# A change to a kernel

A Trainium2 kernel in Tile. Each change is traced through the code before it is run; then its result is given, and at the end why.

## The inputs

From the reference program:

~~~python
D_MODEL = 1024
BATCH = 1
SEQ = 1024
DEPTH = 1
PLE_DIM = 256
N_HEADS = 8
N_KV = 2
HPG = N_HEADS // N_KV
HEAD_DIM = 64
ROT_DIM = HEAD_DIM // 4
ROPE_THETA = 500000.0
CMP_BLOCK = 32
CMP_STRIDE = 16
CMP_HIDDEN = 128
SEL_BLOCK = 64
SEL_TOPK = 16
WINDOW = 512
Q_BLOCK = 128
CONV_CH = 512
CONV_WIDTH = 31
FFN_DIM = 2816
FFN_CONV_WIDTH = 3
EPS = 1e-6
NEG = -1e30
FORCED_SCORE = 1e6
ATT_W = N_HEADS * HEAD_DIM
KV_W = N_KV * HEAD_DIM
IN_COLS = ATT_W + 6 * KV_W + 3 * N_HEADS + 2 * CONV_CH + 2 * D_MODEL
kernel_name = "hybrid_nsa_conformer_convffn_block"
_first_inputs = setup_inputs
_narrow_inputs = setup_inputs
~~~

The reference program's inputs, by name, type and shape:

~~~text
x: float32 [1, 1024, 1024]
p: float32 [1, 1, 1024, 256]
positions: int32 [1, 1024]
norm_mix_g: float32 [1, 1024]
w_in: float32 [1, 1024, 4376]
pe_k: float32 [1, 32, 64]
pe_v: float32 [1, 32, 64]
cmp_k_w1: float32 [1, 2048, 128]
cmp_k_w2: float32 [1, 128, 64]
cmp_v_w1: float32 [1, 2048, 128]
cmp_v_w2: float32 [1, 128, 64]
conv_dw_w: float32 [1, 31, 1, 512]
conv_dw_b: float32 [1, 512]
conv_ln_g: float32 [1, 512]
conv_ln_b: float32 [1, 512]
w_a: float32 [1, 512, 1024]
w_b: float32 [1, 512, 1024]
w_o: float32 [1, 1024, 1024]
norm_ffn_g: float32 [1, 1024]
w_up: float32 [1, 1024, 5632]
ffn_dw_w: float32 [1, 3, 1, 5632]
ffn_dw_b: float32 [1, 5632]
w_down: float32 [1, 2816, 1024]
norm_ple_g: float32 [1, 1024]
w_ple_gate: float32 [1, 1024, 1024]
w_ple_proj: float32 [1, 256, 1024]
norm_final_g: float32 [1024]
~~~

## The kernel

This version passes the check below. Parts that the changes do not touch are left out, as marked.

~~~python
from contextlib import ExitStack
import numpy as np
import concourse.bass as bass
import concourse.tile as tile
from concourse import mybir
from concourse._compat import with_exitstack
F32 = mybir.dt.float32
F32R = mybir.dt.float32r
BF16 = mybir.dt.bfloat16
I32 = mybir.dt.int32
AF = mybir.ActivationFunctionType
OP = mybir.AluOpType
AX = mybir.AxisListType
P = 128
T = 1024
D = 1024
KD = D // P
NCH = T // P
FFN = 2816
# ... lines 20 to 45 left out
def block_kernel(ctx, tc, xT, pT, pos, par_d, w_in, ck1, ck2, cv1, cv2, w_a, w_b, w_o, w_up, w_down,
                 w_pg, w_pp, outT):
    nc = tc.nc
    sb = ctx.enter_context(tc.tile_pool(name="sb", bufs=1))
    dr = ctx.enter_context(tc.tile_pool(name="dr", bufs=1, space=bass.MemoryType.DRAM))
    BUFS = {"sums": 3, "nm": 4, "rr": 3, "H": 4, "M": 4}
    count = [0]
    pools, where = {}, {}
    def open_pool(name, side=None, **bufs):
        pool = tc.tile_pool(name=name, bufs=1, side=side, reuse_waits="tile")
        pools[name] = pool, pool.__enter__(), bufs
        where.update({tag: pools[name][1] for tag in bufs})
        BUFS.update(bufs)
    def close_pool(*names):
        for name in names:
            pool, tiles, bufs = pools.pop(name)
            pool.__exit__(None, None, None)
            for tag in [tag for tag in bufs if where[tag] is tiles]:
                del where[tag]
# ... lines 65 to 74 stand in the diff
        if psum[0] is not None:
            psum[0].__exit__(None, None, None)
        psum[0] = tc.tile_pool(name="ps", bufs=1, space=bass.MemoryType.PSUM, reuse_waits="tile")
        psum[1] = psum[0].__enter__()
        PB.clear()
        PB.update(banks)
    def ps(tag, shape):
        count[0] += 1
        return psum[1].tile(shape, F32, name=f"ps{tag}_{count[0]}", tag="ps" + tag, bufs=PB[tag])
    conv_ps = tc.tile_pool(name="conv_ps", bufs=1, space=bass.MemoryType.PSUM, reuse_waits="tile")
    conv_banks = conv_ps.__enter__()
    psum_banks(A=2, PT=1, F=1)
    def f(ap):
        return ap.bitcast(F32)
    HALF = [slice(0, 512), slice(512, 1024)]
    def split_w(raw, shape, hi_tag="wh", lo_tag="wl", eng=nc.gpsimd):
        hi = t(hi_tag, shape, F32R)
        lo = t(lo_tag, shape, F32R)
        nc.scalar.activation(hi, raw, AF.Copy)
        eng.tensor_tensor(lo, raw, f(hi), op=OP.subtract)
        return hi, lo
    def load_w(src, shape, hi_tag="wh", lo_tag="wl", raw_tag="raw", eng=nc.gpsimd):
        raw = t(raw_tag, shape)
        nc.sync.dma_start(raw, src)
        return split_w(raw, shape, hi_tag, lo_tag, eng)
# ... lines 100 to 103 left out
    def product(pz, w, xh, xl, o=0):
        n = len(xh)
        for k in range(n):
            hi, lo = w[0][:, k, o:o + P], w[1][:, k, o:o + P]
            for s in HALF:
                nc.tensor.matmul(pz[:, s], hi, xh[k][:, s], start=k == 0, stop=False)
                nc.tensor.matmul(pz[:, s], hi, xl[k][:, s], start=False, stop=False)
            for s in HALF:
                nc.tensor.matmul(pz[:, s], lo, xh[k][:, s], start=False, stop=k == n - 1)
    def wcols(w, c0, n, k0=0, k1=KD):
        return w[k0 * P:k1 * P, c0:c0 + n].rearrange("(k p) c -> p k c", p=P)
    par = sb.tile([P, N_PAR], F32, name="par")
    nc.sync.dma_start(par, par_d)
    ident = sb.tile([P, P], F32, name="ident")
    nc.gpsimd.memset(ident, 0.0)
    nc.gpsimd.affine_select(out=ident, in_=ident, pattern=[[-1, P]], compare_op=OP.not_equal, fill=1.0,
# ... lines 120 to 126 stand in the diff
    nc.vector.memset(mhalf, -0.5)
    def rstd_part(sqs, c0, n, tag0="F", tag="PT"):
        cs, s = slice(c0, c0 + n), slice(c0 * P, (c0 + n) * P)
        pt = ps(tag0, [P, n])
        for c in range(n):
            for i, sq in enumerate(sqs):
                nc.tensor.matmul(pt[:, c:c + 1], sq[:, c * P:(c + 1) * P], ones, start=i == 0,
                                 stop=i + 1 == len(sqs))
        first = nc.vector.tensor_scalar(rT[:, cs], pt, 1.0 / D, EPS, op0=OP.mult, op1=OP.add)
        mark = nc.gpsimd.tensor_tensor(rT[:, cs], rT[:, cs], mhalf[:, cs], op=OP.pow)
        pr = ps(tag, [P, n * P])
        for c in range(n):
            nc.tensor.matmul(pr[:, c * P:(c + 1) * P], rT[:, c0 + c:c0 + c + 1].to_broadcast([P, P]), ident,
                             start=True, stop=True)
        return [first, mark, nc.scalar.activation(Rs[:, s], pr, AF.Copy)]
    def rstd(sq, *tags):
        return rstd_part([sq[0]], 0, 4, *tags) + rstd_part([sq[1]], 4, 4, *tags)
    def queued_after(*marks):
        st = ExitStack()
        for m in marks:
            st.enter_context(tc.issue_after(m.ins))
        return st
    def split_gain(j, src, goff, uh, ul):
        g = par[:, goff + j:goff + j + 1]
        hi = nc.scalar.activation(uh, src, AF.Copy, scale=g)
        return hi, nc.vector.scalar_tensor_tensor(ul, src, g, f(uh), op0=OP.mult, op1=OP.subtract)
    def add_sq_half(j, src, sq, hf, eng):
        if j == 0:
            nc.scalar.activation(sq[hf], src[:, HALF[hf]], AF.Square)
        else:
            s = t("PW", [P, 512])
            nc.scalar.activation(s, src[:, HALF[hf]], AF.Square)
            eng.tensor_tensor(sq[hf], sq[hf], s, op=OP.add)
    def new_sq():
        return [t("PW", [P, 512]) for _ in range(2)]
    def add_sq(j, src, sq, *engs):
        for hf in range(2):
            add_sq_half(j, src, sq, hf, engs[hf % len(engs)])
    uh, ul = [], []
    for k in range(KD):
        uh.append(t("U1" if k < 4 else "U2", [P, T], F32R))
        ul.append(t("U1" if k < 4 else "U2", [P, T], F32R))
    sq = new_sq()
    xts, split_marks = [], []
    w_first = load_w(wcols(w_in, C_GLU, P), [P, KD, P])
    for k in range(KD):
        xt = t("H" if k < 4 else "M", [P, T])
        for s in HALF if k < 2 else [slice(0, T)]:
            nc.sync.dma_start(xt[:, s], xT[k * P:(k + 1) * P, s])
            marks = split_gain(k, xt[:, s], O_GMIX, uh[k][:, s], ul[k][:, s])
        xts.append(xt)
        split_marks.append(marks)
        if k == 5:
            w_second = load_w(wcols(w_in, C_GLU + 512, P), [P, KD, P])
# ... lines 181 to 185 left out
    rTh = sb.tile([P, NCH], F32, name="rTh")
    nc.vector.tensor_scalar(rTh, rT, 0.5, None, op0=OP.mult)
    scr = t("Q", [P, T])
    msk = sb.tile([P, 6, P], BF16, name="msk")
# ... lines 190 to 200 left out
    cmask = sb.tile([P, 120], BF16, name="cmask")
    nc.vector.tensor_copy(cmask, cms)
    valid = sb.tile([P, 1], F32, name="valid")
# ... lines 204 to 207 left out
    posi = sb.tile([P, NP], I32, name="posi")
# ... lines 209 to 212 left out
    posf = sb.tile([P, NP], F32, name="posf")
    nc.vector.tensor_copy(posf, posi)
    tg = t("PW", [P, 256])
# ... lines 216 to 218 left out
    cosT = sb.tile([P, NP, 8], F32, name="cosT")
    sinT = sb.tile([P, NP, 8], F32, name="sinT")
# ... lines 221 to 236 left out
    def rope(v, cos, sin, shape, e=nc.vector):
        n = int(np.prod(shape[1:]))
        tm = t("PW", [P, 4, 64])
# ... lines 240 to 248 left out
        lo = (slice(None),) * (len(shape) - 1) + (slice(0, 8),)
        hi = (slice(None),) * (len(shape) - 1) + (slice(8, 16),)
        x1, x2 = v[lo], v[hi]
        e.tensor_tensor(tm[0], x1, cos, op=OP.mult)
        e.tensor_tensor(tm[1], x2, sin, op=OP.mult)
        e.tensor_tensor(tm[2], x2, cos, op=OP.mult)
        e.tensor_tensor(tm[3], x1, sin, op=OP.mult)
        e.tensor_tensor(x1, tm[0], tm[1], op=OP.subtract)
        e.tensor_tensor(x2, tm[2], tm[3], op=OP.add)
    def z_tile(*w):
        pz = ps("A", [P, T])
# ... lines 260 to 262 left out
    def bg(n):
        for _ in range(min(n, len(pending))):
            pending.pop(0)()
# ... lines 266 to 269 left out
    def conv(j, y):
# ... lines 271 to 275 left out
        acc[j] = t("H", [P, T])
        nc.scalar.activation(acc[j], a, AF.Copy)
    cmp_w = {}
    def compress_w(name, w1, tag, ope, h8):
        if h8 == 0:
            cmp_w[name] = [], t("PW", [P, 640])
        ws, kt = cmp_w[name]
        raw = t("M", [P, 8, P])
        nc.sync.dma_start(raw, w1.rearrange("(j p) h -> p j h", p=P)[:, h8 * 8:(h8 + 1) * 8, :])
        ws.append(split_w(raw, [P, 8, P], tag, tag))
        pe = par[:, ope + h8 * 8:ope + h8 * 8 + 8]
        nc.gpsimd.tensor_tensor(raw, raw, pe[:, :, None].to_broadcast([P, 8, P]), op=OP.mult)
        nc.vector.tensor_reduce(kt[:, h8 * 128:(h8 + 1) * 128], raw.rearrange("p j h -> p h j"), AX.X, OP.add)
    W1 = (("k", ck1, "V", O_PEK), ("v", cv1, "K", O_PEV))
    def times_r(dst, pz, early):
        if early:
            nc.scalar.activation(dst, pz, AF.Copy)
            nc.vector.tensor_tensor(dst, dst, Rs, op=OP.mult)
        else:
            nc.vector.tensor_tensor(dst, pz, Rs, op=OP.mult)
    for j in range(4):
        wa = w_first if j == 0 else load_w(wcols(w_in, C_GLU + j * P, P), [P, KD, P])
        pa = z_tile(*wa)
        ya = t("Q", [P, T])
        times_r(ya, pa, j == 0)
        wb = load_w(wcols(w_in, C_GLU + 512 + j * P, P), [P, KD, P]) if j else w_second
        pb = z_tile(*wb)
        yb = t("Q", [P, T])
        times_r(yb, pb, j == 0)
        nc.scalar.activation(yb, yb, AF.Tanh, scale=0.5)
        y = t("PS", [P, T])
        nc.vector.scalar_tensor_tensor(y, yb, 1.0, ya, op0=OP.add, op1=OP.mult)
        conv_y.append(y)
# ... lines 309 to 312 left out
    def ln_half(hf):
        nt = [t("PS", [P, 2, CONV_CH]) for _ in range(2)]
        st = []
        def one(c):
            n = nt[c // 2][:, c % 2, :]
            pt = ps("PT", [P, CONV_CH])
# ... lines 319 to 330 left out
        def back(j):
            pt = ps("PT", [P, 512])
            for c in range(4):
                nc.tensor.transpose(pt[:, c * P:(c + 1) * P], nt[c // 2][:, c % 2, j * P:(j + 1) * P], ident)
            v = t("PW", [P, 512])
            nc.scalar.activation(v, pt, AF.Identity, scale=par[:, O_LG + j:O_LG + j + 1],
                                 bias=par[:, O_LB + j:O_LB + j + 1])
            th = t("PW", [P, 512])
            nc.scalar.activation(th, v, AF.Tanh, scale=0.5)
            nc.vector.scalar_tensor_tensor(v, th, 1.0, v, op0=OP.add, op1=OP.mult)
            nc.sync.dma_start(c_d[j * P:(j + 1) * P, hf * 512:(hf + 1) * 512], v)
        for c in range(4):
            pending.append(lambda c=c: one(c))
        for j in range(4):
            pending.append(lambda j=j: back(j))
    ln_half(0)
    ln_half(1)
    ga_d = dr.tile([D, T], F32, name="ga_d")
    gb_d = dr.tile([D, T], F32, name="gb_d")
    kcmp = sb.tile([P, 2, 64], F32R, name="kcmp")
    vcmp = sb.tile([64, 2, P], F32R, name="vcmp")
    def compress_in(col0):
        pz = z_tile(*load_w(wcols(w_in, col0, P), [P, KD, P]))
        zr = t("Q", [P, T])
        nc.vector.tensor_tensor(zr, pz, Rs, op=OP.mult)
        zv = zr.rearrange("p (m two) -> p two m", two=2)
        x32 = t("M", [P, 2, 512])
        for pr in range(2):
            for g in range(2):
                nc.scalar.activation(x32[pr * 64:(pr + 1) * 64, g, :], zv[g * 64:(g + 1) * 64, pr, :], AF.Copy)
        return x32
    def compress_hidden(x32, tag, wk, bank):
        xh, xl = split_w(x32, [P, 2, 512], tag, tag)
        ws, kt = wk
        pbias = ps("PT", [P, 1])
        phid = ps(bank, [P, N_CMP, 2])
        for j in range(16):
            hi, lo = ws[j // 8]
# ... lines 369 to 375 left out
    def compress(hidden, w2s):
        h1s, ss, w2ts, kvs, pos_ = [], [], [], [], []
        for (phid, pbias, kt), w2 in zip(hidden, w2s):
            h1s.append(kt[:, 128:254].rearrange("p (n g) -> p n g", g=2))
            ss.append(kt[:, 256:382].rearrange("p (n g) -> p n g", g=2))
            w2ts.append(kt[:, 384:448])
            kvs.append(kt[0:64, 512:640].rearrange("p (g d) -> p g d", d=64))
            nc.sync.dma_start(w2ts[-1], w2)
            nc.gpsimd.memset(kvs[-1], 0.0)
        for (phid, pbias, kt), h1, s in zip(hidden, h1s, ss):
# ... lines 386 to 389 left out
        for h1, s in zip(h1s, ss):
            nc.gpsimd.tensor_scalar(s, s, 0.044715, 1.0, op0=OP.mult, op1=OP.add)
            nc.gpsimd.tensor_tensor(s, s, h1, op=OP.mult)
        for h1, s in zip(h1s, ss):
# ... lines 394 to 396 left out
        for h1, w2t, kv in zip(h1s, w2ts, kvs):
            po = ps("PT", [64, 2, 64])
# ... lines 399 to 406 left out
        pk = ps("PT", [P, 2, 64])
        kd = t("PW", [64, 2, 2, 64])
# ... lines 409 to 416 left out
    for j in range(NGA):
        pz = z_tile(*load_w(wcols(w_in, C_GA + j * P, P), [P, KD, P]))
        g_t = t("M", [P, T])
        nc.vector.tensor_tensor(g_t, pz, Rs, op=OP.mult)
        nc.scalar.activation(g_t, g_t, AF.Tanh, scale=0.5)
# ... lines 422 to 427 left out
    psum_banks(PT=2, O=2, F=2)
    gates = sb.tile([P, NCH, 24], F32, name="gates")
    def token_cols(c0, n, tags, evac, nbg=0):
        hs = [load_w(wcols(w_in, c0, n, h * 4, h * 4 + 4), [P, 4, n], *tags) for h in range(2)]
        for c in range(NCH):
            pz = ps("F" if c % 2 else "O", [P, n])
            for k in range(KD):
                wh, wl = hs[k // 4]
                cs = slice(c * P, (c + 1) * P)
# ... lines 437 to 440 left out
    def kv_branch(br, c0, n, tags):
# ... lines 442 to 444 left out
        def evac(c, pz):
# ... lines 446 to 453 left out
            cs = slice(h4 * 4, h4 * 4 + 4)
# ... lines 455 to 464 left out
                pk = ps("PT", [P, 512])
# ... lines 466 to 475 left out
    for g in range(2):
# ... lines 477 to 482 left out
        token_cols(C_Q + g * 256, 256, (("wh", "wl"), ("Q", "PT"))[g], evac_q, 1)
    first_gate = load_w(wcols(w_in, C_GA + NGA * P, P), [P, KD, P])
# ... lines 485 to 488 left out
    psum_banks(S=2, PT=2, O=2, F=2)
    nc.vector.tensor_scalar(gates[:, 0, 0:8], gates[:, 0, 0:8], valid, None, op0=OP.mult)
    oT = [t("H", [P, T]) for _ in range(4)]
# ... lines 492 to 494 left out
    def later(n, fn):
        delayed.setdefault(clock[0] + n, []).append(fn)
    def tick():
        for fn in delayed.pop(clock[0], []):
# ... lines 499 to 501 left out
    def other_matmuls():
        tiles = [(C_GA, j, ga_d) for j in range(NGA, KD)] + [(C_GB, j, gb_d) for j in range(KD)]
        nxt = first_gate
        crs = []
        def c_load():
            j = len(crs)
            cr = t("M" if j % 2 else "raw", [P, T])
            nc.sync.dma_start(cr, c_d[j * P:(j + 1) * P, :])
            crs.append(cr)
        ch, cl = [], []
        def c_split():
            j = len(ch)
            hi, lo = t("U1", [P, T], F32R), t("U1", [P, T], F32R)
            ch.append(hi)
            cl.append(lo)
# ... lines 517 to 522 left out
        for n, (_, j, dst) in enumerate(tiles):
            w = nxt
            for hf in range(2):
                if hf == 0 and n + 1 < len(tiles):
                    jn = tiles[n + 1][0] + tiles[n + 1][1] * P
                    nxt = load_w(wcols(w_in, jn, P), [P, KD, P])
                elif hf == 0:
                    c_load()
                    nxt = load_w(wcols(w_b, 0, 256, 0, 4), [P, 4, 256])
                    c_load()
                pz = ps("F", [P, 512])
                s = slice(hf * 512, (hf + 1) * 512)
                for k in range(KD):
                    for i, (wa, ua) in enumerate(((w[0], uh), (w[0], ul), (w[1], uh))):
# ... lines 537 to 542 left out
                def out(j=j, s=s, pz=pz, dst=dst):
                    g_t = t("M", [P, 512])
                    nc.vector.tensor_tensor(g_t, pz, Rs[:, s], op=OP.mult)
                    def out2():
                        nc.scalar.activation(g_t, g_t, AF.Tanh, scale=0.5)
                        nc.sync.dma_start(dst[j * P:(j + 1) * P, s], g_t)
# ... lines 549 to 551 left out
        for j in range(KD):
            if j % 2 == 0:
                w = nxt
                if j + 2 < KD:
                    nxt = load_w(wcols(w_b, (j + 2) * P, 256, 0, 4), [P, 4, 256])
            b = t("U2", [P, T])
            tb.append(b)
            o = slice((j % 2) * P, (j % 2 + 1) * P)
            for hf in range(2):
                s = slice(hf * 512, (hf + 1) * 512)
                g_t = t("M", [P, 512])
                nc.sync.dma_start(g_t, gb_d[j * P:(j + 1) * P, s])
                pz = ps("F", [P, 512])
                for k in range(4):
                    for i, (wa, ca) in enumerate(((w[0], ch), (w[0], cl), (w[1], ch))):
# ... lines 567 to 570 left out
                nc.vector.scalar_tensor_tensor(b[:, s], g_t, 1.0, pz, op0=OP.add, op1=OP.mult)
# ... lines 572 to 587 left out
    def q_load(c, g):
        qr = t("M", [P, 4, 2, 64])
# ... lines 590 to 593 left out
    def q_prep(c, g):
        qr = Qs[c, g]
        pq = ps("PT", [P, 4, P])
        for h in range(4):
            nc.tensor.transpose(pq[:, h, :], qr[:, h].rearrange("p a d -> p (a d)"), ident)
        Q = Qs[c, g] = t("Q", [P, 4, 2, P], F32R)
        nc.scalar.activation(Q[:, :, 0, :], pq, AF.Copy)
        nc.vector.tensor_tensor(Q[:, :, 1, :], pq, f(Q[:, :, 0, :]), op=OP.subtract)
    def score_steps(c, g, pair):
        steps = []
        for b, br in ((1, "sel"), (2, "win")):
            runs = runs_of(br, c)
            W = len(blocks_of(br, c)) * P
            st = {}
            def step(a, r, br=br, b=b, runs=runs, W=W, st=st):
                Q, K = Qs[c, g], kst[br, g]
                h = 2 * pair + a
                if r == 0:
                    if a == 0:
                        st["sums"] = t("sums", [P, 2])
                    st["p"] = probs[c, g, br, h] = t("PS", [P, T]) if br == "sel" else t("PW", [P, 640])
                    st["nm"] = t("nm", [P, 2])
                p, nm, sums = st["p"], st["nm"], st["sums"]
                i0, n, o, m0 = runs[r]
                pS = ps("S", [P, 512])
                for v in range(2):
                    nc.tensor.matmul(pS[:, :n * P], Q[:, h, v, :], K[:, i0 * P:(i0 + n) * P], start=v == 0,
# ... lines 621 to 627 left out
                def ex():
                    nc.scalar.activation(p[:, :W], p[:, :W], AF.Exp, bias=nm[:, r:r + 1], scale=-1.0,
                                         accum_out=sums[:, a:a + 1])
                later(1, ex)
                if a == 1:
                    def norm():
                        rr = t("rr", [P, 2])
                        nc.vector.reciprocal(rr, sums)
                        for x in range(2):
                            y = probs[c, g, br, 2 * pair + x]
                            i = b * 8 + g * 4 + 2 * pair + x
                            nc.gpsimd.tensor_scalar(y[:, :W], y[:, :W], rr[:, x:x + 1], gates[:, c, i:i + 1],
                                                    op0=OP.mult, op1=OP.mult)
                    later(2, norm)
            for a in range(2):
                for r in range(len(runs)):
                    steps.append(lambda a=a, r=r, step=step: step(a, r))
        return steps
    def cmp_scores(c, g):
        Q = Qs[c, g]
        pS = ps("S", [P, 4, 64])
        for h in range(4):
            for v in range(2):
                nc.tensor.matmul(pS[:, h, :], Q[:, h, v, :], kcmp[:, g, :], start=v == 0, stop=v == 1)
        p = pcs[c, g] = t("M", [P, 4, 64])
# ... lines 653 to 655 left out
        nc.vector.tensor_reduce(nm, p, AX.X, OP.max)
        nc.gpsimd.tensor_tensor(p, p, nm[:, :, None].to_broadcast([P, 4, 64]), op=OP.subtract)
        def b1():
            nc.scalar.activation(p, p, AF.Exp)
        def b2():
            nc.vector.tensor_reduce(sums, p, AX.X, OP.add)
# ... lines 662 to 666 left out
        later(1, b1)
        later(2, b2)
    def cmp_out(c, g):
        pc = pcs[c, g]
        pT_ = ps("PT", [P, 4, P])
        for h in range(4):
            nc.tensor.transpose(pT_[0:64, h, :], pc[:, h, :], ident)
        pt = t("PT", [P, 2, 4, P], F32R)
        nc.scalar.activation(pt[0:64, 0], pT_[0:64], AF.Copy)
        nc.vector.tensor_tensor(pt[0:64, 1], pT_[0:64], f(pt[0:64, 0]), op=OP.subtract)
        def pv():
            pO = pOs[c, g] = ps("O", [P, 4, P])
# ... lines 679 to 681 left out
    def out_steps(c, g, pair):
        todo = [(br, i, kb) for br in ("sel", "win") for i, kb in enumerate(blocks_of(br, c))]
        cols = slice(2 * pair, 2 * pair + 2)
        def step(n):
# ... lines 686 to 688 left out
            pT_ = ps("PT", [P, 2, 2, P])
            for x, (br, i, kb) in enumerate(two):
                for a in range(2):
                    nc.tensor.transpose(pT_[:, x, a, :], probs[c, g, br, 2 * pair + a][:, i * P:(i + 1) * P], ident)
            pt = t("PT", [P, 2, 2, 2, P], F32R)
# ... lines 694 to 696 left out
            def pv():
                pO = pOs[c, g]
                for x, (br, i, kb) in enumerate(two):
# ... lines 700 to 706 left out
        return [lambda n=n: step(n) for n in range(0, len(todo), 2)]
    def flush(c, g):
        pO = pOs[c, g]
        tm = t("M", [64, 4, P])
# ... lines 711 to 759 left out
    psum_banks(A=2, PT=2, O=1, F=1)
    def half_k(j, xh, xl, w):
        pz = ps("A", [P, T])
        product(pz, w, xh, xl, (j % 2) * P)
        return pz
    oh, ol = [], []
    for k in range(4):
        hi, lo = t("K", [P, T], F32R), t("M" if k < 2 else "V", [P, T], F32R)
        nc.scalar.activation(hi, oT[k], AF.Copy)
        nc.vector.tensor_tensor(lo, oT[k], f(hi), op=OP.subtract)
        oh.append(hi)
# ... lines 771 to 780 stand in the diff
        nc.gpsimd.tensor_tensor(g_t, g_t, tb[j], op=OP.add)
        hi, lo = t(mtags[2 * j], [P, T], F32R), t(mtags[2 * j + 1], [P, T], F32R)
        nc.scalar.activation(hi, g_t, AF.Copy, scale=0.5)
        nc.vector.scalar_tensor_tensor(lo, g_t, 0.5, f(hi), op0=OP.mult, op1=OP.subtract)
        mh.append(hi)
        ml.append(lo)
# ... lines 787 to 793 stand in the diff
    a_d = dr.tile([FFN, T], F32, name="a_d")
    g_d = dr.tile([FFN, T], F32, name="g_d")
    N1, N2 = HALF
    ops = {}
    def op_hi(name, src):
        o = t(name, [P, 2, 512], F32R)
        nc.scalar.activation(o[:, 0, :], src, AF.Copy)
        return o
    def op_lo(o, src, eng=nc.vector):
        return eng.tensor_tensor(o[:, 1, :], src, f(o[:, 0, :]), op=OP.subtract)
    def x_op(name, src):
        o = op_hi(name, src)
        op_lo(o, src)
        ops.setdefault(name, []).append(o)
    def normed(j, s, pr):
        g = par[:, O_GFFN + j:O_GFFN + j + 1]
        nc.vector.scalar_tensor_tensor(xs[j][:, s], xs[j][:, s], g, pr, op0=OP.mult, op1=OP.mult)
    def rs_sum(sqs, c0):
        pt = ps("X", [P, 4])
        for c in range(4):
            for i, sq in enumerate(sqs):
                nc.tensor.matmul(pt[:, c:c + 1], sq[:, c * P:(c + 1) * P], ones, start=i == 0, stop=i + 1 == len(sqs))
        nc.vector.tensor_scalar(rT[:, c0:c0 + 4], pt, 1.0 / D, EPS, op0=OP.mult, op1=OP.add)
        nc.gpsimd.tensor_tensor(rT[:, c0:c0 + 4], rT[:, c0:c0 + 4], mhalf[:, c0:c0 + 4], op=OP.pow)
    def rs_row(c0):
        pr = ps("R", [P, 512])
        for c in range(4):
            nc.tensor.matmul(pr[:, c * P:(c + 1) * P], rT[:, c0 + c:c0 + c + 1].to_broadcast([P, P]), ident,
                             start=True, stop=True)
        return pr
    rw, W, sraw = {}, {}, {}
    def up_raw(c):
        rw[c] = t(f"r{c % 2}", [P, KD, P]), t(f"r{c % 2}", [P, KD, P])
        nc.sync.dma_start(rw[c][0], wcols(w_up, c * P, P))
        nc.sync.dma_start(rw[c][1], wcols(w_up, (NF + c) * P, P))
        fa, fg = [r.rearrange("p k c -> p (k c)") for r in rw[c]]
        rw[c] = {"A11": fa[:, N1], "A12": fa[:, N2], "A21": fg[:, N1], "A22": fg[:, N2]}
    def up_sum(name, c):
        r = rw[c]
        if name == "S4":
            o = sraw[c, "S2"]
            nc.vector.tensor_tensor(o, r["A12"], o, op=OP.subtract)
        else:
            o = ps("X", [P, 512])
            x, y, op = {"S1": (r["A21"], r["A22"], OP.add), "S3": (r["A11"], r["A21"], OP.subtract),
                        "S2": (sraw.get((c, "S1")), r["A11"], OP.subtract)}[name]
            nc.vector.tensor_tensor(o, x, y, op=op)
        sraw[c, name] = o
    def up_hi(name, c):
        W[c, name] = op_hi(name, sraw[c, name] if name[0] == "S" else rw[c][name])
    def up_lo(name, c):
        if name[0] == "S":
            op_lo(W[c, name], sraw[c, name])
        else:
            op_lo(W[c, name], rw[c][name], nc.gpsimd)
    def up_w(name, c):
        if name[0] == "S":
            up_sum(name, c)
        up_hi(name, c)
        up_lo(name, c)
    xs = [t("H" if j < 4 else "M", [P, T]) for j in range(KD)]
    last_sq = []
# ... lines 856 to 862 stand in the diff
            for k in range(KD):
                mm3(pz, w[0][:, k, :], w[1][:, k, :], mh[k][:, s], ml[k][:, s], k == 0, k == KD - 1)
            nc.vector.tensor_tensor(ht, ht, pz, op=OP.add)
            nc.sync.dma_start(h_d[j * P:(j + 1) * P, s], ht)
            if j == 0:
                nc.scalar.activation(sq, ht, AF.Square)
            else:
                x2 = t("PW", [P, 512])
                nc.scalar.activation(x2, ht, AF.Square)
                if j < KD - 1:
                    to = sq if j < KD - 2 else t("PW", [P, 512])
                    nc.vector.tensor_tensor(to, sq, x2, op=OP.add)
                    sq = to
            if hf == 0 and j == 5:
                up_raw(0)
            if hf == 1 and j == 0:
                up_w("A11", 0)
                up_w("A12", 0)
            if hf == 1 and j == 1:
                rs_sum(last_sq, 0)
                pr = rs_row(0)
                for i in range(KD):
                    normed(i, N1, pr)
# ... lines 886 to 892 stand in the diff
        ph.append(hi)
        pl.append(lo)
    pws = [load_w(wcols(w_pp, 0, 512, 0, 2), [P, 2, 512])]
    def up_product(pz, w, x, first, last):
        w = w.rearrange("p a (k c) -> p a k c", c=P)
        for k in range(4):
# ... lines 899 to 903 left out
    def P1(c):
        B[c, 1] = ps("B1", [P, 512])
        up_product(B[c, 1], W[c, "A11"], ops["B11"], True, False)
    def P5(c):
        B[c, 3] = ps("B3", [P, 512])
        up_product(B[c, 3], W[c, "S1"], ops["T1"], True, False)
    def P6(c):
        B[c, 2] = ps("B2", [P, 512])
        up_product(B[c, 2], W[c, "S2"], ops["T2"], True, False)
    def P2(c):
        up_product(B[c, 1], W[c, "A12"], ops["B21"], False, True)
    def P7(c):
        up_product(B[c, 2], W[c, "S3"], ops["T3"], False, False)
    def P4(c):
        up_product(B[c, 2], W[c, "A22"], ops["T4"], False, True)
    def P3(c):
        up_product(B[c, 3], W[c, "S4"], ops["B22"], False, True)
    def first_tap(c, g):
        cc = c + NF * g
        a = conv_a[c, g] = t("M", [P, T])
        nc.scalar.activation(a, z[c, g], AF.Identity, scale=par[:, O_FW + 3 * cc + 2:O_FW + 3 * cc + 3],
                             bias=par[:, O_FB + cc:O_FB + cc + 1])
    def tap(c, g, i):
        a, v, w = conv_a[c, g], z[c, g], O_FW + 3 * (c + NF * g) + 2 - i
        nc.vector.scalar_tensor_tensor(a[:, i:], v[:, :T - i], par[:, w:w + 1], a[:, i:], op0=OP.mult, op1=OP.add)
        if i == 2:
            nc.sync.dma_start((g_d if g else a_d)[c * P:(c + 1) * P, :], a)
    def add(out, x, y):
# ... lines 932 to 938 stand in the diff
        more = c + 1 < NF
        late = c > 0
        if k == 0:
            P6(c)
            if late:
                if more:
                    up_sum("S1", c + 1)
                    up_hi("S1", c + 1)
                tap(c - 1, 1, 1)
                if more:
                    up_lo("S1", c + 1)
        elif k == 1:
            z[c, 0], z[c, 1] = t("H", [P, T]), t("H", [P, T])
            P2(c) if late else None
            add(z[c, 0][:, N2], zs1[c], B[c, 2])
            if late:
                if more:
                    up_sum("S2", c + 1)
                    up_hi("S2", c + 1)
                first_tap(c - 1, 0)
                if more:
                    up_lo("S2", c + 1)
        elif k == 2:
            P7(c)
            nc.scalar.activation(z[c, 0][:, N1], B[c, 1], AF.Copy)
            if more:
                up_w("A12", c + 1)
            if late:
                tap(c - 1, 1, 2)
        elif k == 3:
            if more:
                P1(c + 1)
            add(z[c, 1][:, N2], zs1[c], B[c, 2])
            add(z[c, 1][:, N2], z[c, 1][:, N2], B[c, 3])
            if late and more:
                up_w("S3", c + 1)
        elif k == 4:
            P4(c)
            if more:
                get_s1(c + 1)
            if c + 2 < NF:
                up_w("A11", c + 2)
            if late:
                tap(c - 1, 0, 1)
        elif k == 5:
            P3(c)
            add(z[c, 1][:, N1], zs1[c], B[c, 2])
            if more:
                up_w("A22", c + 1)
            if late:
                tap(c - 1, 0, 2)
        else:
            if more:
                P5(c + 1)
            add(z[c, 0][:, N2], z[c, 0][:, N2], B[c, 3])
            if late and more:
                up_w("S4", c + 1)
            first_tap(c, 1)
            if c + 3 < NF:
# ... lines 998 to 1009 stand in the diff
        def two():
            nc.gpsimd.tensor_tensor(a, a, g_t, op=OP.mult)
        def three():
            nc.scalar.activation(hi, a, AF.Copy, scale=0.5)
            nc.vector.scalar_tensor_tensor(lo, a, 0.5, f(hi), op0=OP.mult, op1=OP.subtract)
        return (hi, lo), [one, two, three]
    with tc.manual_schedule(engines={nc.tensor.engine, nc.scalar.engine, nc.vector.engine, nc.gpsimd.engine}):
        pzs = {}
        def p_mm(j):
            pzs[j] = ps("A", [P, T])
            product(pzs[j], pws[j // 4], ph, pl, (j % 4) * P)
        def p_out(j):
            for s in HALF:
                o = t("PW", [P, 512])
                nc.scalar.activation(o, pzs[j][:, s], AF.Copy)
                nc.sync.dma_start(pp_d[j * P:(j + 1) * P, s], o)
# ... lines 1026 to 1103 stand in the diff
        extras = {(0, 0): [L(up_w, "A11", 1), L(t4, 0), L(t4, 1)],
                  (0, 1): [L(t4_lo, 0), L(t4, 2), L(t4_lo, 1)], (0, 2): [L(t4, 3), L(t4_lo, 2), L(t4_lo, 3)],
                  (0, 3): [L(b22, 0), L(b22, 1), L(b22_lo, 0), L(b22, 2), L(b22_lo, 1)],
                  (0, 4): [L(b22, 3), L(b22_lo, 2), L(b22_lo, 3), L(up_w, "S1", 1)],
                  (0, 5): [L(up_w, "S2", 1)], (0, 6): [L(up_w, "S3", 1), L(up_w, "S4", 1)]}
# ... lines 1109 to 1126 stand in the diff
        c = NF - 1
        tap(c, 1, 1)
        first_tap(c, 0)
# ... lines 1130 to 1178 stand in the diff
    vl = [t("X", [P, T], F32R) for j in range(KD)]
    for pieces in passes:
        for j in range(KD):
            down(ws, prev[1], j, [tokens(piece) for piece in pieces])
            for piece in pieces:
                s = tokens(piece)
                split_gain(j, h[j][:, s], O_GPLE, vh[j][:, s], vl[j][:, s])
                x2 = t("PW", [P, piece[1] * P]) if j else sq3[piece]
# ... lines 1187 to 1189 left out
    def final(j, pieces):
        s = slice(pieces[0][0] * P, (pieces[-1][0] + pieces[-1][1]) * P)
        g = par[:, O_GFIN + j:O_GFIN + j + 1]
        nc.vector.scalar_tensor_tensor(h[j][:, s], h[j][:, s], g, Rs[:, s], op0=OP.mult, op1=OP.mult)
        nc.sync.dma_start(outT[j * P:(j + 1) * P, s], h[j][:, s])
    for pieces in passes:
# ... lines 1196 to 1202 stand in the diff
                nc.sync.dma_start(pp, pp_d[j * P:(j + 1) * P, s])
                pz = ps("A", [P, m])
                for k in range(KD):
                    mm3(pz, w[0][:, k, :], w[1][:, k, :], vh[k][:, s], vl[k][:, s], k == 0, k == KD - 1)
                if j == 0 and piece[0] < 6:
                    rstd_part([sq3[piece]], *piece)
                elif j == 3 and piece == (4, 2):
                    rstd_part([sq3[6, 2]], 6, 2)
                g_t = t("g", [P, m])
                x2 = t("g", [P, m]) if j else sq4[piece]
                nc.vector.tensor_tensor(g_t, pz, Rs[:, s], op=OP.mult)
                nc.scalar.activation(g_t, g_t, AF.Tanh, scale=0.5)
                nc.vector.scalar_tensor_tensor(g_t, g_t, 1.0, pp, op0=OP.add, op1=OP.mult)
                mark = nc.vector.scalar_tensor_tensor(h[j][:, s], g_t, 0.5, h[j][:, s], op0=OP.mult, op1=OP.add)
                nc.scalar.activation(x2, h[j][:, s], AF.Square)
                if 0 < j < KD - 1:
                    nc.vector.tensor_tensor(sq4[piece], sq4[piece], x2, op=OP.add)
                if j == KD - 1:
                    rstd_part([sq4[piece], x2], *piece)
            if pieces is passes[1]:
                with queued_after(mark):
                    final(j, passes[0])
# ... lines 1225 to 1231 stand in the diff
    import concourse.bacc as _bacc
    from concourse.bass_utils import run_bass_kernel_spmd as _run
    def cols(v):
        return np.asarray(v).reshape(-1, P).T
    def taps(w, k):
        w = np.asarray(w).reshape(k, -1, P)
# ... lines 1238 to 1242 left out
    ins = [("xT", np.asarray(x)[0].T), ("pT", np.asarray(p)[0, 0].T), ("pos", np.asarray(positions)[0]),
           ("par", packed), ("w_in", w_in[0]), ("ck1", cmp_k_w1[0]), ("ck2", cmp_k_w2[0]),
           ("cv1", cmp_v_w1[0]), ("cv2", cmp_v_w2[0]), ("w_a", w_a[0]), ("w_b", w_b[0]), ("w_o", w_o[0]),
           ("w_up", w_up[0]), ("w_down", w_down[0]), ("w_pg", w_ple_gate[0]), ("w_pp", w_ple_proj[0])]
    nc = _bacc.Bacc("TRN2", target_bir_lowering=False, num_devices=1)
    arrays, args = {}, []
    for name, a in ins:
        a = np.ascontiguousarray(a)
        arrays[f"in_{name}"] = a
        args.append(nc.dram_tensor(f"in_{name}", a.shape, mybir.dt.from_np(a.dtype), kind="ExternalInput").ap())
    args.append(nc.dram_tensor("outT", (D, T), F32, kind="ExternalOutput").ap())
# ... lines 1254 to 1257 left out
~~~

## The check

Each version is built for the chip and then run in the instruction-level simulator with its race detector on. The run must end, and the outputs must be finite and agree with the reference within bounds. A version can fail by a data race, a semaphore race, a deadlock, NaN or inf, wrong values, a read of memory that it has not written, or a refusal by the build. The simulator fills memory that was never written with NaN and refuses most reads of bytes that still belong to an earlier tile. Tile gives a tile its slot at its first write; tiles of one tag take their slots in the order in which the code first writes them, while other ready work may be reordered; a deadlock over slots is found when the kernel is built.

## Change 1, to the kernel above

~~~diff
--- before.py
+++ after.py
@@ -65,10 +65,11 @@
     def t(tag, shape, dt=F32):
         count[0] += 1
         return where.get(tag, sb).tile(shape, dt, name=f"{tag}_{count[0]}", tag=tag, bufs=BUFS.get(tag, 1))
-    open_pool("a1", U1=8, PS=4, Q=2, PT=2)
+    open_pool("wp", raw=2, PW=4, wh=2, wl=2)
+    open_pool("a1", U1=8, PS=4, Q=2, PT=2, Rs=1)
     open_pool("a4", "right", V=4)
     open_pool("a3", "right", U2=8)
-    open_pool("a2", "right", K=4, raw=2, PW=4, wh=2, wl=2)
+    open_pool("a2", "right", K=4)
     PB = {}
     psum = [None, None]
     def psum_banks(**banks):
@@ -120,7 +121,7 @@
                             base=0, channel_multiplier=1)
     ones = sb.tile([P, 1], F32, name="ones")
     nc.vector.memset(ones, 1.0)
-    Rs = sb.tile([P, T], F32, name="Rs")
+    Rs = t("Rs", [P, T])
     rT = sb.tile([P, NCH], F32, name="rT")
     rTs = sb.tile([P, NCH], F32, name="rTs")
     mhalf = sb.tile([P, NCH], F32, name="mhalf")
@@ -771,10 +772,15 @@
         ol.append(lo)
     mtags = ["PS"] * 4 + ["Q"] * 2 + ["PT"] * 2 + ["U1"] * 8
     mh, ml = [], []
+    first_wo = []
     for j in range(KD):
         if j % 2 == 0:
             w = load_w(wcols(w_a, j * P, 256, 0, 4), [P, 4, 256])
+        if j == KD - 2:
+            first_wo.append(load_w(wcols(w_o, 0, P), [P, KD, P]))
         pz = half_k(j, oh, ol, w)
+        if j == KD - 1:
+            first_wo.append(load_w(wcols(w_o, P, P), [P, KD, P]))
         g_t = t("M", [P, T])
         nc.sync.dma_start(g_t, ga_d[j * P:(j + 1) * P, :])
         nc.vector.scalar_tensor_tensor(g_t, g_t, 1.0, pz, op0=OP.add, op1=OP.mult)
@@ -787,7 +793,7 @@
     close_pool("a2", "a3", "a4")
     open_pool("bw", "right", r0=2, A11=1, A12=1)
     open_pool("x1", "right", B11=4, B21=4)
-    open_pool("a2", "right", K=4, raw=2, PW=4, wh=2, wl=2)
+    open_pool("a2", "right", K=4)
     psum_banks(A=2, R=1, Q=1, X=2)
     h_d = dr.tile([D, T], F32, name="h_d")
     pp_d = dr.tile([D, T], F32, name="pp_d")
@@ -856,7 +862,7 @@
     for hf, s in enumerate(HALF):
         sq = ps("Q", [P, 512])
         for j in range(KD):
-            w = load_w(wcols(w_o, j * P, P), [P, KD, P])
+            w = first_wo.pop(0) if first_wo else load_w(wcols(w_o, j * P, P), [P, KD, P])
             ht = xs[j][:, s]
             nc.sync.dma_start(ht, xT[j * P:(j + 1) * P, s])
             pz = ps("A", [P, 512])
@@ -886,7 +892,7 @@
                     x_op("B11" if i < 4 else "B21", xs[i][:, N1])
         last_sq = [sq, x2]
     close_pool("a1")
-    open_pool("b1", T1=4, T2=4, S1=1, S2=1, S3=1, S4=1, A22=1, r1=2, s1=2)
+    open_pool("b1", T1=4, T2=4, T3=4, S1=1, S2=1, S3=1, S4=1, A22=1)
     ph, pl = [], []
     for k in range(2):
         hi, lo = load_w(pT[k * P:(k + 1) * P, :], [P, T], "K", "K")
@@ -932,7 +938,7 @@
         nc.vector.tensor_tensor(out, x, y, op=OP.add)
     zs1 = {}
     def get_s1(c):
-        zs1[c] = t("s1", [P, 512])
+        zs1[c] = t("PW", [P, 512])
         nc.scalar.activation(zs1[c], B[c, 1], AF.Copy)
     prod, slots = {1: P1, 2: P2, 3: P3, 4: P4, 5: P5, 6: P6, 7: P7}, 7
     def slot(c, k, extra):
@@ -998,12 +1004,12 @@
                 up_raw(c + 3)
         for e in extra:
             e()
-    def hidden(c, tags):
+    def hidden(c, tags, eng=nc.sync):
         tf, tth, tfs = tags
         a, g_t, th = t(tf, [P, T]), t(tf, [P, T]), t(tth, [P, T])
         hi, lo = t(tfs, [P, T], F32R), t(tfs, [P, T], F32R)
-        nc.sync.dma_start(g_t, g_d[c * P:(c + 1) * P, :])
-        nc.sync.dma_start(a, a_d[c * P:(c + 1) * P, :])
+        eng.dma_start(g_t, g_d[c * P:(c + 1) * P, :])
+        eng.dma_start(a, a_d[c * P:(c + 1) * P, :])
         def one():
             nc.scalar.activation(th, g_t, AF.Tanh, scale=0.5)
             nc.vector.scalar_tensor_tensor(a, th, 1.0, a, op0=OP.add, op1=OP.mult)
@@ -1026,78 +1032,82 @@
         p_mm(0)
         for name in ("S1", "S2"):
             up_w(name, 0)
+        rs_sum(last_sq, 4)
         pws.append(load_w(wcols(w_pp, 512, 512, 0, 2), [P, 2, 512]))
-        up_raw(1)
         p_mm(1)
-        rs_sum(last_sq, 4)
-        up_hi("A22", 0)
+        pr = rs_row(4)
+        p_out(0)
         up_w("S3", 0)
-        p_out(0)
-        up_w("S4", 0)
-        op_lo(W[0, "A22"], rw[0]["A22"])
         p_mm(2)
-        pr = rs_row(4)
         p_out(1)
-        p_mm(3)
         def t1_raw(i):
+            normed(i, N2, pr)
             t1[i] = ps("X", [P, 512])
             nc.vector.tensor_tensor(t1[i], xs[i][:, N2], xs[i][:, N1], op=OP.subtract)
-        def x_hi(name, src):
-            ops.setdefault(name, []).append(op_hi(name, src))
-        t1 = {}
-        normed(0, N2, pr)
-        t1_raw(0)
-        x_hi("T1", t1[0])
-        for i in range(4):
-            if i < 3:
-                normed(i + 1, N2, pr)
-                t1_raw(i + 1)
-                x_hi("T1", t1[i + 1])
+            x_hi("T1", t1[i])
+        def t1_lo(i):
             op_lo(ops["T1"][i], t1[i])
-            if i == 1:
-                p_out(2)
-                p_mm(4)
-        p_out(3)
-        p_mm(5)
+        def x_hi(name, src, tag=None):
+            ops.setdefault(name, []).append(op_hi(tag or name, src))
         def t2_raw(i):
             x1, x2 = xs[i], xs[i + 4]
             normed(i + 4, N2, pr)
             nc.vector.tensor_tensor(x1[:, N2], x2[:, N2], x1[:, N2], op=OP.subtract)
             nc.vector.tensor_tensor(x1[:, N1], x1[:, N2], x1[:, N1], op=OP.add)
             x_hi("T2", x1[:, N1])
+        def t2_lo(i):
+            op_lo(ops["T2"][i], xs[i][:, N1])
+        t1 = {}
+        t1_raw(0)
+        t1_raw(1)
+        p_mm(3)
+        p_out(2)
+        t1_lo(0)
+        t1_raw(2)
+        t1_lo(1)
+        p_mm(4)
+        t1_raw(3)
+        p_out(3)
+        t1_lo(2)
+        t1_lo(3)
+        up_w("S4", 0)
+        p_mm(5)
+        p_out(4)
         t2_raw(0)
-        for i in range(4):
-            if i < 3:
-                t2_raw(i + 1)
-            op_lo(ops["T2"][i], xs[i][:, N1])
-            if i == 1:
-                p_out(4)
-                p_mm(6)
-            if i == 3:
-                p_out(5)
-                p_mm(7)
-        up_raw(2)
+        t2_raw(1)
+        p_mm(6)
+        p_out(5)
+        t2_lo(0)
+        t2_raw(2)
+        t2_lo(1)
+        p_mm(7)
         p_out(6)
+        t2_raw(3)
+        t2_lo(2)
+        t2_lo(3)
         p_out(7)
+        up_hi("A22", 0)
+        op_lo(W[0, "A22"], rw[0]["A22"])
         close_pool("a2")
-        open_pool("b2", T3=4, T4=4, B22=4)
+        open_pool("b2", "right", r1=2, T4=2)
+        up_raw(1)
         psum_banks(B1=2, B2=2, B3=2, X=2)
-        P1(0)
-        get_s1(0)
-        P5(0)
-        P2(0)
-        late = []
         for i in range(4):
             x_hi("T3", xs[i][:, N2])
+        P1(0)
+        P5(0)
+        get_s1(0)
+        P2(0)
         for i in range(4):
             op_lo(ops["T3"][i], xs[i][:, N2])
+        up_raw(2)
         def t4(i):
             nc.vector.tensor_tensor(xs[i + 4][:, N1], xs[i + 4][:, N1], xs[i][:, N1], op=OP.subtract)
-            x_hi("T4", xs[i + 4][:, N1])
+            x_hi("T4", xs[i + 4][:, N1], ("T4", "T4", "raw", "raw")[i])
         def t4_lo(i):
             op_lo(ops["T4"][i], xs[i + 4][:, N1])
         def b22(i):
-            x_hi("B22", xs[i + 4][:, N2])
+            x_hi("B22", xs[i + 4][:, N2], ("wh", "wh", "wl", "wl")[i])
         def b22_lo(i):
             op_lo(ops["B22"][i], xs[i + 4][:, N2])
         L = lambda g, *v: lambda: g(*v)
@@ -1109,18 +1119,19 @@
         x0, x1 = NF - 1, NF - 2
         groups = [list(range(g0, min(g0 + FG, NF))) for g0 in range(0, NF, FG)]
         first_fs, first_ws, steps = [], [], []
-        def first_hidden(c):
-            fs, st = hidden(c, ("T1", "S1", "B11"))
+        def first_hidden(c, *tags):
+            fs, st = hidden(c, tags)
             first_fs.append(fs)
             steps.extend(st)
         def step(n):
             for _ in range(n):
                 steps.pop(0)()
-        def first_down(c):
-            first_ws.append(load_w(w_down[c * P:(c + 1) * P, :], [P, D], "T2", "T2", "r0"))
-        extras.update({(x0, 0): [L(first_hidden, 0), L(step, 1)], (x0, 1): [L(first_hidden, 1), L(step, 1), L(first_down, 0)],
-                       (x0, 2): [L(step, 1)], (x0, 3): [L(step, 1)], (x0, 4): [L(first_down, 1)],
-                       (x0, 5): [L(step, 1)], (x0, 6): [L(step, 1)]})
+        def first_down(c, eng):
+            first_ws.append(load_w(w_down[c * P:(c + 1) * P, :], [P, D], "T2", "T2", "T1", eng))
+        extras.update({(x1, 3): [L(first_hidden, 0, "r0", "A11", "B11")], (x1, 4): [L(step, 1)], (x1, 5): [L(step, 1)],
+                       (x1, 6): [L(step, 1), L(first_hidden, 1, "T1", "S1", "B11")],
+                       (x0, 1): [L(step, 1), L(first_down, 0, nc.vector)], (x0, 3): [L(step, 1)],
+                       (x0, 4): [L(first_down, 1, nc.vector)], (x0, 5): [L(step, 1)]})
         for c in range(NF):
             for k in range(slots):
                 slot(c, k, extras.get((c, k), []))
@@ -1130,49 +1141,70 @@
         tap(c, 1, 2)
         tap(c, 0, 1)
         tap(c, 0, 2)
-    psum_banks(O=8)
-    h = []
-    for j in range(KD):
-        h.append(t("H" if j < 4 else "M", [P, T]))
-        nc.sync.dma_start(h[j], h_d[j * P:(j + 1) * P, :])
-    def down_weights(cs, *tags):
-        return [load_w(w_down[c * P:(c + 1) * P, :], [P, D], *tags) for c in cs]
-    def down(ws, fs, j, parts):
-        js = slice(j * P, (j + 1) * P)
-        pds = [ps("O", [P, s.stop - s.start]) for s in parts]
-        n = len(ws)
-        for i in range(n):
+        psum_banks(O=8)
+        h = [None] * KD
+        def down_mm(ws, fs, j, parts):
+            js = slice(j * P, (j + 1) * P)
+            pds = [ps("O", [P, s.stop - s.start]) for s in parts]
+            n = len(ws)
+            for i in range(n):
+                for s, pd in zip(parts, pds):
+                    nc.tensor.matmul(pd, ws[i][0][:, js], fs[i][0][:, s], start=i == 0, stop=False)
+                    nc.tensor.matmul(pd, ws[i][0][:, js], fs[i][1][:, s], start=False, stop=False)
+                for s, pd in zip(parts, pds):
+                    nc.tensor.matmul(pd, ws[i][1][:, js], fs[i][0][:, s], start=False, stop=i == n - 1)
+            return pds
+        def down_add(pds, j, parts):
             for s, pd in zip(parts, pds):
-                nc.tensor.matmul(pd, ws[i][0][:, js], fs[i][0][:, s], start=i == 0, stop=False)
-                nc.tensor.matmul(pd, ws[i][0][:, js], fs[i][1][:, s], start=False, stop=False)
-            for s, pd in zip(parts, pds):
-                nc.tensor.matmul(pd, ws[i][1][:, js], fs[i][0][:, s], start=False, stop=i == n - 1)
-        for s, pd in zip(parts, pds):
-            nc.vector.tensor_tensor(h[j][:, s], h[j][:, s], pd, op=OP.add)
-    for j in range(KD):
-        down(first_ws, first_fs, j, HALF)
-    close_pool("x1", "bw", "b2", "b1")
-    open_pool("c1", "right", F=4, PW=4, g=2)
-    open_pool("c2", X=16, fs=8, dw=6, th=1, raw=2)
-    def all_hidden(cs):
-        out = []
-        for c in cs:
-            fs, steps = hidden(c, ("F", "th", "fs"))
-            for s in steps:
-                s()
-            out.append(fs)
-        return out
-    for cs in groups[1:-1]:
-        fs = all_hidden(cs)
-        ws = down_weights(cs, "dw", "dw")
-        for j in range(KD):
-            down(ws, fs, j, HALF)
-    prev = groups[-1], all_hidden(groups[-1])
+                nc.vector.tensor_tensor(h[j][:, s], h[j][:, s], pd, op=OP.add)
+        def down(ws, fs, j, parts, early=lambda: None):
+            pds = down_mm(ws, fs, j, parts)
+            early()
+            down_add(pds, j, parts)
+        def next_group(cs, tags):
+            eng = nc.scalar if cs[0] == groups[1][0] else nc.sync
+            (fa, a), (fb, b) = [hidden(c, ("F", "th", "fs"), eng) for c in cs]
+            raws = [t("raw", [P, D]) for c in cs]
+            for c, raw in zip(cs, raws):
+                eng.dma_start(raw, w_down[c * P:(c + 1) * P, :])
+            ws = []
+            def weights(i):
+                ws.append(split_w(raws[i], [P, D], *tags[i]))
+            def both(*g):
+                return lambda: [x() for x in g]
+            steps = [a[0], both(a[1], b[0]), both(a[2], b[1]), lambda: weights(0), b[2], lambda: weights(1)]
+            return (fa, fb), ws, steps
+        fs, ws = first_fs, first_ws
+        order = (0, 1, 4, 5, 2, 3, 6, 7)
+        for g, cs in enumerate(groups[:-1]):
+            if g == 0:
+                for j in order:
+                    h[j] = t("M" if j in (4, 5, 6, 7) else "H", [P, T])
+                    nc.sync.dma_start(h[j], h_d[j * P:(j + 1) * P, :])
+            else:
+                nxt = next_group(groups[g + 1], (("X", "X"),) * 2 if g + 1 < len(groups) - 1 else (("dw", "dw"), ("g", "g")))
+            if g == 0:
+                for j in order[:4]:
+                    down(ws, fs, j, HALF)
+                pds = [down_mm(ws, fs, j, HALF) for j in order[4:]]
+                close_pool("b2", "x1", "bw", "b1")
+                open_pool("c1", "right", F=4, g=2)
+                open_pool("c2", X=16, fs=8, dw=2, th=1)
+                nxt = next_group(groups[1], (("X", "X"),) * 2)
+                for i, st in enumerate(nxt[2]):
+                    st()
+                    if i < 4:
+                        down_add(pds[i], order[4 + i], HALF)
+            else:
+                for i, j in enumerate(order):
+                    down(ws, fs, j, HALF, nxt[2][i] if i < len(nxt[2]) else lambda: None)
+            fs, ws = nxt[:2]
+        prev = groups[-1], fs
     passes = [[(0, 4), (4, 2)], [(6, 2)]]
     def tokens(piece):
         return slice(piece[0] * P, (piece[0] + piece[1]) * P)
     psum_banks(A=3, O=3, PT=1, F=1)
-    ws = down_weights(prev[0], "dw", "dw")
+    Rs = t("th", [P, T])
     sq3 = new_sq()
     sq3 = {(0, 4): sq3[0], (4, 2): sq3[1][:, 0:256], (6, 2): sq3[1][:, 256:512]}
     vh = [t("X", [P, T], F32R) for j in range(KD)]
@@ -1196,7 +1228,7 @@
         sq4 = {piece: t("PW", [P, piece[1] * P]) for piece in pieces}
         for j in range(KD):
             eng = nc.vector if pieces is passes[1] and j % 2 else nc.gpsimd
-            w = load_w(wcols(w_pg, j * P, P), [P, KD, P], "dw", "dw", eng=eng)
+            w = load_w(wcols(w_pg, j * P, P), [P, KD, P], eng=eng)
             for piece in pieces:
                 s, m = tokens(piece), piece[1] * P
                 pp = t("F", [P, m])
@@ -1225,7 +1257,7 @@
     for j in range(KD):
         final(j, passes[1])
     psum[0].__exit__(None, None, None)
-    close_pool("c1", "c2")
+    close_pool("c1", "c2", "wp")
 def kernel(x, p, positions, norm_mix_g, w_in, pe_k, pe_v, cmp_k_w1, cmp_k_w2, cmp_v_w1, cmp_v_w2, conv_dw_w,
            conv_dw_b, conv_ln_g, conv_ln_b, w_a, w_b, w_o, norm_ffn_g, w_up, ffn_dw_w, ffn_dw_b, w_down,
            norm_ple_g, w_ple_gate, w_ple_proj, norm_final_g):
~~~

### Trace

1. Hunks in order.
 - Pools: `raw, PW, wh, wl` move from `a2` to a new left pool `wp`. `Rs` becomes a tag of `a1`.
 - `Rs = t("Rs", [P, T])`.
 - `first_wo`: two w_o loads are made early in the w_a loop and popped in the w_o loop.
 - `a2` is reopened with K only. `b1` gains T3 and loses r1 and s1. `get_s1` uses PW.
 - `hidden` takes a DMA engine.
 - The start of the manual schedule is reordered: `up_raw(1)`, `up_w("S4", 0)`, the T1/T2 steps and A22 all move. `b2` is now right-side with r1 and T4=2; parts of T4 and B22 go into raw, wh and wl.
 - `first_hidden` and `first_down` get new tags and slots.
 - The down phase moves inside the manual schedule, with `next_group` and early pool closes. `Rs` is rebound to tag th.
 - w_pg uses wh/wl. The last close adds `wp`.

2. Pool order and space. Left stack: wp, a1, then wp, b1, then wp, c2. Right stack: a4, a3, a2; then bw, x1, a2; then bw, x1, b2; then c1. `close_pool("b2", "x1", "bw", "b1")` unwinds each side from its top. In KiB, wp is 8.75+10+8.75+8.75 = 36.25. The first phase holds the same tiles as before, since Rs only left sb. The c phase is 36.25+24+108 = 168.25, the same as 36.25+68+16+32+16 in the b phase. Space closes.

3. `first_wo`. At j=6, w_a's last pair takes one wh/wl slot and w_o column 0 takes the other, which `half_k(5)` has finished with. At j=7 the second load stands after `half_k(j, oh, ol, w)`, the last reader of the w_a pair. The pops serve j=0 and j=1 of hf=0, and j=2 loads as usual. Shapes [P,4,256] and [P,KD,P] are both 4096 bytes. This is sound.

4. `Rs`. Is it read between `close_pool("a1")` and the rebinding? `normed` takes `pr`, and `times_r` and `compress_in` run earlier. `rstd_part` looks up the name when called, so the later calls write the th tile before `final` reads it. It closes on `Rs = t("th", [P, T])`.

5. PSUM tag X at the start of the manual schedule. The banks are `psum_banks(A=2, R=1, Q=1, X=2)`: 4+1+1+2 = 8 banks, so X has two slots. The users in new order:
 - `up_w("S1", 0)`: `o = ps("X", [P, 512])`, slot x0.
 - `up_w("S2", 0)`: slot x1, computed from S1. S1's last reader is then done and x0 is free.
 - `rs_sum(last_sq, 4)`: `pt = ps("X", [P, 4])` takes x0, freed by its `tensor_scalar`.
 - `up_w("S3", 0)`: x0 again, freed by its `op_lo`.

6. When is S2's slot free? `up_sum` for S4 says `o = sraw[c, "S2"]` and then `nc.vector.tensor_tensor(o, r["A12"], o, op=OP.subtract)`. S4 is built in S2's own PSUM tile, so x1 stays held until S4's `up_hi` and `up_lo` are done. In the old text `up_w("S4", 0)` came right after S3, ahead of every t1 tile, leaving both slots for T1. In the new text it stands after `t1_lo(2)` and `t1_lo(3)`.

7. T1 steps with x1 held.
 - `t1_raw(0)`: `t1[0] = ps("X", [P, 512])`, written by vector, takes x0. `x_hi` reads it on scalar.
 - `t1_raw(1)`: `t1[1]` needs a third X slot at its first write, a vector `tensor_tensor`. x0 is held by t1[0], whose remaining reader is `t1_lo(0)`: `op_lo(ops["T1"][i], t1[i])`, with default `eng=nc.vector`. x1 is held by S2.
 - In the text, `t1_lo(0)` comes after `t1_raw(1)`, and `up_w("S4", 0)` comes later still. Both releasing instructions are vector work.

8. Could vector run `t1_lo(0)` ahead of the blocked write? The block is under `with tc.manual_schedule(engines={... nc.vector.engine ...})`, which names vector among the engines kept in written order. So the write of t1[1] waits for a slot that only vector instructions behind it can free. No other engine can release x0 or x1. A, R and Q have their own banks, and no `psum_banks` call comes before `psum_banks(B1=2, ...)` further down. Every later T1 step has the same shortage until S4. This is a cycle over slots.

9. Was the old order tight but legal? There S4 ended first, then `t1_raw(0)`, `t1_raw(1)`, `op_lo(0)`, `t1_raw(2)`: two live X tiles at most. The count agrees with X=2.

10. Remaining places, briefly. The zs1 tiles in PW: `get_s1(c+1)` at k=4 and the last read of zs1[c] at k=5 give two live of four. T4[2..3] in raw and B22 in wh/wl come after the splits and after `p_mm(7)`, the last readers of those slots. `first_hidden(0, "r0", "A11", "B11")` at (20,3) follows `P1(21)`, the last reader of A11 and B11, and raw 20 in r0 was finished during c=19. `first_hidden(1, "T1", ...)` at (20,6) follows `P5(21)`. `first_down` at (21,1) follows `P6(21)`, the last reader of T2, and its raws fill T1's other two slots.

11. Down phase. `pds` holds 4×2 = 8 O tiles against O=8, all readable by later `down_add` calls, and no next-group step needs PSUM. dw=2 and g=2 hold one hi/lo pair each. No fault appears here.

12. Weighing. The memory moves appear sound. The certain item on the printed lines is the X-tag shortage: three live tiles (S2, t1[0], t1[1]) in two slots, with the releases queued behind the blocked write on an engine in manual order. It is met at slot allocation, so the build should report a deadlock before any data is computed. The one doubt is whether the manual schedule might let vector work pass a blocked write. The forecast is a deadlock.

Verdict before the run: it deadlocks (chance of passing: 10 in 100).

### Result

The version deadlocked.

~~~text
DeadlockException: Deadlock detected!
Tile r0_1752_9106 (needed by I-9108, InstDMACopy from kernel.py::833) is waiting for a slot of tag 'r0' of pool 'bw' (bufs=2); all of that tag's slots are held by r0_1619_8347, r0_1620_8348.
Tile psX_1714_8892 (needed by I-8893, InstTensorTensor from kernel.py::1046) is waiting for a slot of tag 'psX' of pool 'ps' (bufs=2); all of that tag's slots are held by psX_1697_8816, psX_1712_8887.
Tile psA_1721_8922 (needed by I-8923, InstMatmult from kernel.py::110) is waiting for a slot of tag 'psA' of pool 'ps' (bufs=2); all of that tag's slots are held by psA_1709_8867, psA_1716_8896.
If the tiles on a line above must be live at the same time, raise bufs= for their tag or give some of them another tag.
  line 1286, in kernel: with tile.TileContext(nc, schedule_with_timeline_sim=True) as tc:
~~~

## Trying a fix

Steps 6 to 8 found it. `psX_1697_8816` is S2's tile, `psX_1712_8887` is `t1[0]`, and the refused `psX_1714_8892` is `t1[1]`. The `r0` and `psA` lines, waiting for `up_raw(2)` and `p_mm(4)`, follow from it. S4 must end before `t1_raw(0)`; moving it suffices.

~~~diff
--- before.py
+++ after.py
@@ -1039,4 +1039,5 @@
         p_out(0)
         up_w("S3", 0)
+        up_w("S4", 0)
         p_mm(2)
         p_out(1)
@@ -1071,5 +1072,4 @@
         t1_lo(2)
         t1_lo(3)
-        up_w("S4", 0)
         p_mm(5)
         p_out(4)
~~~

With S4 finished before `t1_raw(0)`, T1 holds at most two X tiles, and each third write follows the `t1_lo` that frees its slot. S4 needs only `rw[0]` and S2, both ready, and its own tag in `b1`; no space total changes. `p_mm` keeps two A tiles, and A22 still frees `r0` before `up_raw(2)`. The remaining risk is a second fault in the reworked down phase that the build never reached, which lowers the chance moderately. Chance of passing: 80 in 100.

The patched version passed the check.

The pass confirms that placing S4 ahead of the T1 steps cures the fault, and the check found no second fault behind it, the down phase included; the patched version was not run on a chip. That S4 "must end before `t1_raw(0)`" is stricter than the slots ask: with the T1 steps in their new order, S4 has to stand before `t1_raw(1)`, the first write that needs a third slot. Between `t1_raw(0)` and `t1_raw(1)` only S2's tile and t1[0] would be live, and S4's vector and scalar work could free S2's slot; that place was not tried. The patch gives up only the later place of S4, so S4's work no longer stands behind the T1 steps in the written order. No other printed place needs mending. The other hunks passed together; none was tested alone.

## Why change 1 failed

`up_sum` builds S4 in place, so the X slot taken for S2 is held until S4's `up_hi` and `up_lo` have read it. A tag with two slots cannot serve a third first write while the instructions that would free one stand later on the same engine, and `tc.manual_schedule` keeps vector in written order. That vector keeps the written order is read from the `engines=` set of the block, and the deadlock bears it out. Before the change, `up_w("S4", 0)` stood ahead of each T1 tile and protected these lines.

On a chip. The build stops while the instructions are being ordered, so no program exists and nothing reaches a chip.

The trace in hindsight. Steps 6 to 8 decided it. The result settles the doubt in step 12: the manual schedule did not let vector pass the blocked write.

Step 8 is right where it says "Every later T1 step has the same shortage until S4." With S2 holding one slot, `t1_raw(2)` stands after `t1_lo(0)`, but t1[1] would still be live, so it is short; `t1_raw(3)` follows `t1_lo(1)`, with t1[2] live, and is short too.

The pass of the patched version agrees with the closings in steps 3, 4, 10 and 11.

To carry over. When a step is moved later inside a manually ordered block, or a first write is moved ahead of it, check whether the step holds the last reader of a tile, and count the live tiles of that tile's tag at each first write that now stands before the step.
